# A change to a kernel

A Trainium2 kernel in raw Bass. Each change is traced through the code before it is run; then its result is given, and at the end why.

## The inputs

From the reference program:

~~~python
D_MODEL = 1024
BATCH = 1
SEQ = 256
DEPTH = 2
N_GROUPS = 4
GROUP_W = D_MODEL // N_GROUPS
EPS = 1e-6
MLSTM_HEADS = 4
MLSTM_DH = GROUP_W // MLSTM_HEADS
MLSTM_CONV = 4
MLSTM_CHUNK = 64
MLA_HEADS = 4
MLA_NOPE = 64
MLA_ROPE = 32
MLA_V = GROUP_W // MLA_HEADS
MLA_Q_RANK = 192
MLA_KV_RANK = 128
ROPE_BASE = 10000.0
Q_BLOCK = 128
GLA_HEADS = 4
GLA_DK = GROUP_W // (2 * GLA_HEADS)
GLA_DV = GROUP_W // GLA_HEADS
GLA_GATE_RANK = 16
GLA_TAU = 16.0
GLA_CHUNK = 64
CONV_CH = GROUP_W
CONV_WIDTH = 31
D_FF = 256 * ((8 * D_MODEL // 3 + 255) // 256)
N_EXPERTS = 8
TOP_K = 2
MOE_BLOCK = 256
N_DENSE = (DEPTH + 1) // 2
N_MOE = DEPTH // 2
IN_SPLITS = (
    2 * MLSTM_HEADS * MLSTM_DH,
    MLSTM_HEADS * MLSTM_DH,
    MLSTM_HEADS * MLSTM_DH,
    2 * MLSTM_HEADS,
    MLA_Q_RANK,
    MLA_KV_RANK,
    MLA_ROPE,
    GLA_HEADS * GLA_DK,
    GLA_HEADS * GLA_DK,
    GLA_HEADS * GLA_DV,
    GLA_HEADS * GLA_DV,
    GLA_GATE_RANK,
    2 * CONV_CH,
)
~~~

## The kernel

This version passes the check below. Parts that the changes do not touch are left out, as marked.

~~~python
import math
from contextlib import ExitStack
import numpy as np
import concourse.bass as bass
from concourse import mybir
F32 = mybir.dt.float32
F32R = mybir.dt.float32r
I32 = mybir.dt.int32
U32 = mybir.dt.uint32
ALU = mybir.AluOpType
ACT = mybir.ActivationFunctionType
AX_X = mybir.AxisListType.X
LN_EXP = "natural_log_exp_and_others"
P = 128
# ... lines 15 to 18 left out
SPLIT = 3
# ... lines 20 to 34 left out
N_IN = len(IN_ORDER)
# ... lines 36 to 44 left out
N_OUT = 4
# ... lines 46 to 88 left out
    at = RING_PLACE[v]
# ... lines 90 to 98 left out
    def done(self, ins):
        self.n += 1
        ins.then_inc(self.sem, 1)
    def wait(self, lag=0):
        if self.n > lag:
            self.eng.wait_ge(self.sem, self.n - lag)
def build(nc, x, positions, norm1_g, w_in, mlstm_conv_w, mlstm_conv_b, mlstm_gate_b,
# ... lines 106 to 109 left out
    DEPTH, D, _ = w_in.shape
    S = x.shape[1]
    TT = S // P
    KD = D // P
# ... lines 114 to 116 left out
    E = moe_w_gate.shape[1]
# ... lines 118 to 121 left out
    LAYER_PIECES = [0, N_IN + N_OUT + N_FFN]
    MOE0 = LAYER_PIECES[1] + N_IN + N_OUT
# ... lines 124 to 126 left out
    def sb(name, shape, dt=F32, where=ctx):
        return where.enter_context(nc.sbuf_tensor(name, shape, dt))
    with ctx:
# ... lines 130 to 160 left out
        ident = sb("ident", [P, P])
# ... lines 162 to 181 left out
        before = sb("before", [P, P])
# ... lines 183 to 186 left out
        with ExitStack() as part:
            sel = sb("sel", [P, TT, P], F32, part)
            selT = sb("selT", [P, TT, P], F32, part)
        ctx.enter_context(nc.sbuf_tensor("keep_ln", [P, 2, 256], F32))
        router = sb("router", [P, KD, E])
# ... lines 192 to 211 left out
        rstd = sb("rstd", [P, TT, 4])
# ... lines 213 to 252 left out
        with ExitStack() as part:
# ... lines 254 to 268 left out
            ident_r = sb("ident_r", [P, P], F32R, part)
            mask_kr = sb("mask_kr", [P, P], F32R, part)
# ... lines 271 to 277 stand in the diff
            sg = sb("sg", [P, TT, WIDE], F32, part)
            hid = sb("hid", [P, TT, WIDE], F32, part)
# ... lines 280 to 282 left out
            zeros = sb("zeros", [P, D], F32, part)
        with ExitStack() as part:
            rank_slot = sb("rank_slot", [P, PIECE], F32, part)
            raw_slots = sb("raw_slots", [P, 2, PIECE], F32, part)
            with ExitStack() as norms:
                norm_sq = sb("norm_sq", [P, D], F32, norms)
            fin_g = sb("fin_g", [P, D], F32, part)
            size_f = 4 * (1024 + 1024 + 4096 + 1024 - 96)
        ctx.enter_context(nc.sbuf_tensor("keep_b", [P, max(size_b, size_f) // 4 + 96], F32))
        with ExitStack() as part:
            with ExitStack() as rows:
                yrows = sb("yrows", [P, D], F32, rows)
                xrows = sb("xrows", [P, D], F32, rows)
            u32 = sb("u32", [P, KD, S], F32, part)
            spare = sb("spare", [P, KD, S], F32, part)
# ... lines 298 to 303 stand in the diff
            keys = sb("keys", [P, TT, JOBS + 1], F32, part)
            wts = sb("wts", [P, TT, JOBS], F32, part)
# ... lines 306 to 316 left out
            jobs_f = sb("jobs_f", [P, OVER + 1], F32, part)
            jobs_i = sb("jobs_i", [P, OVER + 1], I32, part)
# ... lines 319 to 324 stand in the diff
        with ExitStack() as part:
            low_raw = sb("low_raw", [P, SPLIT, PIECE], F32, part)
        low = sb("low", [P, SPLIT, PIECE], F32R)
        tokens_d = nc.dram_tensor("token_rows", [S, D], F32, kind="Internal").ap()
        tokens_q = tokens_d.rearrange("r (q d) -> (r q) d", q=4)
        xrows_q = xrows[:, :].rearrange("p (j d) -> p j d", j=4)
        ones_at = [part[:, 768:1024].rearrange("p (t n) -> p t n", t=TT) for part in (yrows, xrows)]
# ... lines 332 to 343 stand in the diff
        OUT_BANKS = (3, 6, 7, 5)
        SCATTER_BANKS = (0, 1, 2, 3)
# ... lines 346 to 352 left out
        DENSE_ACC = ((2, 3), (5, 6))
        ACC_BANKS = (5, 6)
# ... lines 355 to 361 stand in the diff
        sems = {}
        for name in (
                "x0_in", "x1_in", "ident_ready", "pos_in", "stage_zero", "norm1_in", "rows_in", "gateb_in", "ln_in", "moe_in", "ukv_in",
                "consts", "cols_tr", "cols_ready", "ang_ready", "b_half",
                "high_ready", "low_ready", "piece_used",
                "h_ready", "rstd_ready", "un_ready", "norm_tr", "uth_ready", "utl_ready",
# ... lines 368 to 374 left out
                "p_tr", "pT_ready", "pv_ready", "y_a", "ga_ready", "gs_ready", "go_ready",
# ... lines 376 to 382 stand in the diff
                "scat_ready", "added", "scaled_ready", "row_ready", "tokens_written", "places_ready", "ones_ready", "rows_added", "out_ready", "end_moved",
# ... lines 384 to 389 left out
        moe_slots = [ring[:, v, :] for v in MOE_SLOTS] + [low_raw[:, i, :] for i in range(SPLIT)] + [raw_slots[:, i, :] for i in range(2)] + [un_slot[:, :], rank_slot[:, :]]
        moe_loaded, moe_slots = in_place(moe_loaded), in_place(moe_slots)
        def bc(ap, shape):
            return ap.to_broadcast(shape)
# ... lines 394 to 502 left out
        def _(sp):
            def load(n, dst_src):
                if BEFORE_OF[n] is not None:
                    sp.wait_ge(s["low_ready"], BEFORE_OF[n] + 1)
                assert len(dst_src) == 2
                for dst, src in dst_src:
                    sp.dma_start(dst, src).then_inc(loaded[SLOT_OF[n]], 16)
# ... lines 510 to 529 left out
            def load_ffn(n0, l, wg, wu, wd):
                for i, (kind, c) in enumerate(FFN_ORDER):
                    n = n0 + i
                    if i == EARLY:
                        sp.wait_ge(*mixers_done(l))
# ... lines 535 to 550 left out
            for t in range(TT):
                sp.dma_start(h[:, t, :], x[0, t * P:(t + 1) * P, :]).then_inc(s[f"x{t}_in"], 16)
            for p in range(N_IN):
                if p == 4:
                    sp.wait_ge(s["rows_in"], 16 * 11)
# ... lines 556 to 563 left out
            def expert(e, j):
# ... lines 565 to 567 left out
                for p, (kind, i) in enumerate(MOE_ORDER):
                    g = N_FFN * j + p
                    if not isinstance(j, int):
                        if p >= RING:
                            sp.wait_ge(s["piece_used"], used_of(j, p - RING))
                    elif g >= DEEP:
                        sp.wait_ge(s["piece_used"], MOE0 + g - DEEP + 1)
                    elif RING_PLACE[g] < RING:
                        for freed, count in SLOT_FREED.get(MOE_SLOTS[RING_PLACE[g]], ()):
                            sp.wait_ge(s[freed], count)
                        sp.wait_ge(s["low_ready"], BEFORE_OF[MOE0 + RING_PLACE[g]] + 1)
                    elif RING_PLACE[g] < RING + SPLIT:
                        sp.wait_ge(s["piece_used"], MOE0 - SPLIT + RING_PLACE[g] - RING + 1)
                    elif RING_PLACE[g] < RING + SPLIT + 2:
                        sp.wait_ge(*mixers_done(1))
# ... lines 583 to 588 stand in the diff
                        src = wd[256 * i:256 * i + 256, :].rearrange("(p s) n -> p (s n)", s=2)
                    else:
                        src = (wu if kind == "u" else wg)[:, 0, PIECE * i:PIECE * i + PIECE]
                    if isinstance(j, int) and g == N_JOBS * N_FFN - 1:
                        sp.dma_start(dst[:, 0:D], src[:, 0:D]).then_inc(moe_loaded[place_of(j, p)], 16)
                        sp.dma_start(dst[:, D:2 * D], src[:, D:2 * D]).then_inc(s["end_moved"], 16)
                    else:
                        sp.dma_start(dst, src).then_inc(moe_loaded[place_of(j, p)], 16)
# ... lines 597 to 604 stand in the diff
            sp.wait_ge(s["jobs_ready"], 2)
            n_over = sp.value_load(jobs_i[0:1, OVER:OVER + 1], min_val=0, max_val=OVER)
            with sp.If(n_over > 0):
                with sp.Fori(E, n_over + E) as j:
                    sp.wait_ge(s["piece_used"], used_of(j - 1, N_FFN - 1))
                    expert(sp.value_load(jobs_i[0:1, bass.ds(j - E, 1)], min_val=0, max_val=E - 1), j)
            sp.wait_ge(s["out_ready"], 2)
            sp.dma_start(out[0, 0:P, :], h[:, 0, :]).then_inc(s["end_moved"], 16)
            sp.wait_ge(s["out_ready"], 3)
            sp.dma_start(out[0, P:2 * P, 512:D], h[:, 1, 512:D]).then_inc(s["end_moved"], 16)
            sp.wait_ge(s["end_moved"], 16 * 4)
        @block.gpsimd
        def _(pool):
# ... lines 618 to 644 left out
            rows = lambda i, n: stage[i:i + n, 0, :]
# ... lines 646 to 658 left out
            for l in range(DEPTH):
                pool.dma_start(gate_b[:, l, :], bc(mlstm_gate_b[l:l + 1, :], [P, 8])).then_inc(s["gateb_in"], 16)
# ... lines 661 to 690 left out
            for l in range(DEPTH):
# ... lines 692 to 728 left out
                if l == 0:
                    pool.dma_start(router[:, :, :], moe_router[0].rearrange("(k p) e -> p k e", p=P)).then_inc(s["moe_in"], 16)
# ... lines 731 to 733 left out
                for i, src in enumerate((conv_ln_g, conv_ln_b)):
                    pool.dma_start(ln_gb[:, i, :], bc(src[l:l + 1, :], [P, 256])).then_inc(s["ln_in"], 16)
# ... lines 736 to 779 left out
                if l == 0:
# ... lines 781 to 783 left out
                    pool.dma_start(slots_d.rearrange("(p e) c -> p (e c)", e=E), zeros[:, :]).then_inc(s["tokens_in"], 16)
            pool.wait_ge(*mixers_done(1))
            for j in range(E):
# ... lines 787 to 797 stand in the diff
            for k, w in enumerate((w1, w2)):
                chain.done(pool.tensor_copy(pairs[:, :, k, 0], w[:, :]))
                chain.done(pool.tensor_copy(pairs[:, :, k, 2], tokcode[:, :]))
            chain.wait()
            for t in range(TT):
# ... lines 803 to 814 stand in the diff
            chain.done(pool.tensor_copy(by_slot[:, 2, :], table[:, :, 0]))
            chain.done(pool.tensor_scalar(twin_t[0:64, :], table[0:64, :, 2], -1.0, float(S), ALU.mult, ALU.add))
            chain.done(pool.tensor_copy(twin_w[0:64, :], table[0:64, :, 0]))
            chain.done(pool.tensor_scalar(pair_slot[0:64, 0, :], table[0:64, :, 2], -1.0, float(S), ALU.mult, ALU.add))
            chain.done(pool.tensor_copy(pair_slot[0:64, 1, :], table[0:64, :, 0]))
            chain.wait()
            for r in range(3):
                for q in range(4):
                    chain.done(pool.tensor_copy(by_part[32 * q:32 * q + 32, r, :, :], by_slot[32 * r:32 * r + 32, :, :]))
# ... lines 824 to 833 left out
            def gather_rows(n):
                if n > 1:
                    pool.wait_ge(s["xT_tr"], n - 1)
                else:
                    pool.wait_ge(s["first_T"], 2)
                chain.done(pool.memset(xrows_q[:, 0:chunks_of(n), :], 0.0))
                chain.wait()
                for r in range(chunks_of(n)):
                    pool.indirect_dma_start(xrows_q[:, r, :], None, tokens_q[:, :], bass.IndirectOffsetOnAxis(quad_idx[:, r, n:n + 1], 0),
                                            bounds_check=4 * S - 1, oob_is_err=False).then_inc(s["tokens_in"], 16)
# ... lines 844 to 846 left out
        def _(act):
            chain = Chain(act, s["act_chain"])
            def split_high(n, width=PIECE):
                act.wait_ge(loaded[SLOT_OF[n]], 32 * FILL_OF[n])
                if n >= SPLIT:
                    act.wait_ge(s["piece_used"], n - SPLIT + 1)
                act.activation(high[:, n % SPLIT, 0:width], slot(n)[:, 0:width], ACT.Copy).then_inc(s["high_ready"], 1)
            def tile_rstd(t, k=None, squares=un, halves=False):
                if halves:
                    for i in range(2):
                        act.wait_ge(s["h_ready"], 4 * k + 2 * t + i + 1)
# ... lines 858 to 862 left out
                else:
                    if k is not None:
                        act.wait_ge(s["h_ready"], 4 * k + 2 * t + 2)
# ... lines 866 to 870 left out
                act.activation(rstd[:, t, 0:1], lnv[:, t, 0:1], ACT.Exp, scale=-0.5).then_inc(s["rstd_ready"], 1)
# ... lines 872 to 875 left out
            def tile_gains(k, first, t, banks, steps=range(4)):
                for g in steps:
                    act.wait_ge(s["norm_tr"], steps_before(k) + 4 * t + g + 1)
                    for i in range(2):
                        kd = 2 * g + i
# ... lines 881 to 883 left out
            def gains_of(k, first, at, g, b):
                act.wait_ge(s["norm_tr"], steps_before(k) + at + 1)
                for i in range(2):
                    kd = 2 * g + i
# ... lines 888 to 905 left out
            def ffn(n0, start):
# ... lines 907 to 911 left out
                for c in range(CHUNKS):
# ... lines 913 to 915 left out
                    act.wait_ge(s["piece_used"], n0 + at + 1)
# ... lines 917 to 928 left out
            for l in range(DEPTH):
# ... lines 930 to 932 left out
                def used(name):
                    act.wait_ge(s["piece_used"], n0 + IN_AT[name] + 1)
                def tiles2(name, w):
                    return bank[Z_BANK[name]][:, 0:TT * w].rearrange("p (t n) -> p t n", t=TT)
                if l:
# ... lines 938 to 945 left out
                    act.wait_ge(s["piece_used"], n - SPLIT + 1)
                    act.activation(high[:, n % SPLIT, 0:PIECE // 2], slot(n)[:, 0:PIECE // 2], ACT.Copy).then_inc(s["b_half"], 1)
                    tile_gains(3 * l, NORM1 + KD * l, 1, START_BANKS[l])
                    act.activation(high[:, n % SPLIT, PIECE // 2:], slot(n)[:, PIECE // 2:], ACT.Copy).then_inc(s["high_ready"], 1)
# ... lines 950 to 970 left out
                else:
                    act.wait_ge(s["tokens_in"], ZEROED)
# ... lines 973 to 1135 left out
                if l == 0:
# ... lines 1137 to 1140 left out
                    tile_gains(3 * l + 2, NORM2 + KD * l, 1, SPLIT_BANKS)
                    for t in range(TT):
                        tile_rstd(t, 0)
                    act.preload_act_table(ACT.Silu)
                    act.wait_ge(s["rstd_ready"], 4)
                    ffn(DENSE0, start=3)
            def u32_out(t):
                act.wait_ge(s["norm_tr"], steps_before(5) + 2 * t + 1)
                act.activation(u32[:, 0:4, t * P:(t + 1) * P], bank[ROUTE_BANKS[t][0]][:, :].rearrange("p (k n) -> p k n", k=4),
                               ACT.Copy).then_inc(s["u32_act"], 1)
            act.wait_ge(s["utl_ready"], steps_before(5))
# ... lines 1152 to 1174 stand in the diff
            last.then_inc(s["egap_ready"], 1)
            act.preload_act_table(ACT.Silu)
            def results(n):
# ... lines 1178 to 1181 left out
                act.wait_ge(s["piece_used"], N_FFN * n + MOE0)
                if j in HALF_JOBS:
                    for i in range(2):
                        at = slice(i * 256, (i + 1) * 256)
# ... lines 1186 to 1189 left out
            def silu_bank(j, b, last):
                if b < last:
                    act.wait_ge(s["bank_done"], ends_before(j) + (b + 1))
                else:
                    act.wait_ge(s["piece_used"], used_of(j, SEGS - 1))
# ... lines 1195 to 1210 left out
            def x_out(x, n):
                for k in range(4):
                    last = act.activation(x[:, k, 0:n], bank[5][:, k * n:(k + 1) * n], ACT.Copy, scale=gains[:, k:k + 1])
                last.then_inc(s["x_act"], 1)
# ... lines 1215 to 1225 left out
            def half(j, kind="plain"):
                if kind == "over":
# ... lines 1228 to 1230 left out
                    for t in range(TT):
                        act.dma_start(over_x[:, t, :], tokens_d.rearrange("(t p) d -> t p d", t=TT)[t, :, :]).then_inc(moe_loaded[DEEP - 2], 16)
# ... lines 1233 to 1247 left out
            def finish(n):
                act.preload_act_table_set(LN_EXP)
                act.wait_ge(s["piece_used"], N_FFN * n + MOE0)
                act.activation(yrows[0:64, 0:512], bank[ACC_BANKS[0]][0:64, :], ACT.Copy, scale=wslot[0:64, :]).then_inc(s["yh_ready"], 1)
# ... lines 1252 to 1257 stand in the diff
                act.wait_ge(s["added"], 4 * n_jobs - (4 * E - 1 - i))
                at = slice(half * 512, (half + 1) * 512)
                chain.done(act.activation(squares[:, t, at], h[:, t, at], ACT.Square, accum_out=ss[:, t, half:half + 1]))
                chain.wait()
                if half == 0:
                    chain.done(act.activation(ss[:, t, 0:1], ss[:, t, 0:1], ACT.Copy, scale=1.0 / D, bias=EPS))
                else:
                    chain.done(act.activation(lnv[:, t, 0:1], ss[:, t, 1:2], ACT.Ln, bias=ss[:, t, 0:1], scale=1.0 / D))
                    chain.wait()
                    act.activation(rstd[:, t, 0:1], lnv[:, t, 0:1], ACT.Exp, scale=-0.5).then_inc(s["rstd_ready"], 1)
            act.wait_ge(s["rstd_ready"], 10)
# ... lines 1269 to 1273 left out
        def _(dve):
            chain = Chain(dve, s["dve_chain"])
            def split_low(n, width=PIECE):
                dve.wait_ge(s["high_ready"], n + 1)
                to = low[:, n % SPLIT, :]
                dve.tensor_tensor(to[:, 0:width], slot(n)[:, 0:width],
                                  high[:, n % SPLIT, 0:width].bitcast(F32), ALU.subtract).then_inc(s["low_ready"], 1)
            def normalize(l, t):
                dve.wait_ge(s["rstd_ready"], 4 * l + t + 1)
                for i in range(2):
                    at = slice(i * 512, (i + 1) * 512)
                    dve.tensor_scalar(un[:, t, at], h[:, t, at], rstd[:, t, 0:1], None, ALU.mult).then_inc(s["un_ready"], 1)
            def tile_gains(k, first, t, banks, steps=range(4)):
                for g in steps:
                    dve.wait_ge(s["uth_ready"], steps_before(k) + 4 * t + g + 1)
                    for i in range(2):
                        kd = 2 * g + i
# ... lines 1291 to 1295 left out
            def gains_of(k, first, at, g, b):
                dve.wait_ge(s["uth_ready"], steps_before(k) + at + 1)
                for i in range(2):
                    kd = 2 * g + i
# ... lines 1300 to 1303 left out
            def ffn(n0, scale, start):
# ... lines 1305 to 1309 left out
                for c in range(CHUNKS):
# ... lines 1311 to 1325 left out
                    last.then_inc(s["hTl_ready"], 1)
            def add_half(t, half, b, sem, value):
                dve.wait_ge(s[sem], value)
                dst = h[:, t, half * 512:(half + 1) * 512]
                dve.tensor_tensor(dst, bank[b][:, :], dst, ALU.add).then_inc(s["h_ready"], 1)
# ... lines 1331 to 1334 left out
            for l in range(DEPTH):
# ... lines 1336 to 1338 left out
                def used(name):
                    dve.wait_ge(s["piece_used"], n0 + IN_AT[name] + 1)
# ... lines 1341 to 1345 left out
                    add_tile(1, DENSE_ACC[1], "piece_used", DENSE0 + N_FFN)
# ... lines 1347 to 1360 left out
                if l:
                    dve.wait_ge(s["moe_in"], 16)
                    dve.tensor_tensor(router[:, :, :], router[:, :, :], bc(cols[:, 0, NORM2 + KD:NORM2 + 2 * KD].unsqueeze(2), [P, KD, E]),
                                      ALU.mult).then_inc(s["router_ready"], 1)
                if l == 0:
                    split_in("l1")
                if l:
# ... lines 1368 to 1371 left out
                    dve.tensor_tensor(low[:, n % SPLIT, PIECE // 2:], slot(n)[:, PIECE // 2:],
                                      high[:, n % SPLIT, PIECE // 2:].bitcast(F32), ALU.subtract).then_inc(s["low_ready"], 1)
# ... lines 1374 to 1411 left out
                dve.tensor_tensor(gb[:, :, :], zl[:, :, 0:8], bc(gate_b[:, l:l + 1, :], [P, TT, 8]), ALU.add).then_inc(s["gates_in"], 1)
# ... lines 1413 to 1468 left out
                dve.tensor_tensor(y[:, :, 256:512].rearrange("p t (h n) -> p t h n", h=HEADS),
                                  bank[7][:, :].rearrange("p (t h n) -> p t h n", t=TT, h=HEADS),
                                  bc(psums[:, :, :].unsqueeze(3), [P, TT, HEADS, DH]), ALU.mult).then_inc(s["y_a"], 1)
# ... lines 1472 to 1540 left out
                if l == 0:
                    add_tile(*out_tiles[0])
                    tile_gains(3 * l + 2, NORM2 + KD * l, 0, SPLIT_BANKS)
# ... lines 1544 to 1546 left out
                    tile_gains(3 * l + 2, NORM2 + KD * l, 1, SPLIT_BANKS)
                    dve.wait_ge(s["rstd_ready"], 4)
                    ffn(DENSE0, rstd, 2)
                else:
                    add_tile(*out_tiles[0])
            def u32_out(t):
# ... lines 1553 to 1564 stand in the diff
                chain.wait()
                chain.done(dve.tensor_copy(idf[:, t, :], idx8[:, t, :]))
                chain.wait()
                chain.done(dve.tensor_tensor(oh[:, t, :, :], bc(iota[:, 0:E].unsqueeze(1), [P, 2, E]),
                                             bc(idf[:, t, 0:2].unsqueeze(2), [P, 2, E]), ALU.is_equal))
                chain.wait()
# ... lines 1571 to 1581 stand in the diff
            chain.done(dve.scalar_tensor_tensor(out=rank1[:, :, :], in0=bank[2][:, 0:TT * E].rearrange("p (t e) -> p t e", t=TT), scalar=1.0,
                                                in1=routed[:, :, :].bitcast(F32), op0=ALU.add, op1=ALU.mult))
# ... lines 1584 to 1586 left out
            dve.wait_ge(s["rstd_ready"], 6 + TT)
            for t in range(TT):
                last = dve.tensor_scalar(slots_of(sel[:, t, 0:96]), ranks_of(iota[:, 0:96]), keys[:, t, 0:1], rstd[:, t, 0:1], ALU.is_equal, ALU.mult)
# ... lines 1590 to 1592 left out
            def route_weights():
                dve.wait_ge(s["over_ready"], 1)
                dve.wait_ge(s["egap_ready"], 1)
# ... lines 1596 to 1711 left out
            def tokens_turned(n):
                dve.wait_ge(s["tokens_in"], 16 * before_of(n + 1, chunks_of) - 16 * chunks_of(0) + SLOTTED)
                if n > 1:
                    dve.wait_ge(s["piece_used"], used_of(n - 2, 2 * SEGS - 1))
# ... lines 1716 to 1719 left out
                dve.tensor_tensor(x, x, bc(gains[:, :].unsqueeze(2), [P, KD, 32 * r]), ALU.mult).then_inc(s["xT_tr"], 1)
            def x_out(x, n):
                dve.tensor_tensor(x[:, 4:8, 0:n], bank[6][:, 0:4 * n].rearrange("p (k n) -> p k n", k=4),
                                  bc(gains[:, 4:8].unsqueeze(2), [P, 4, n]), ALU.mult).then_inc(s["x_dve"], 1)
            def gated(j, b, last):
# ... lines 1725 to 1727 left out
                else:
                    dve.wait_ge(s["piece_used"], used_of(j, 2 * SEGS - 1))
# ... lines 1730 to 1733 left out
            def finish(n):
                dve.wait_ge(s["selT_ready"], n - (E - 1))
                dve.wait_ge(s["piece_used"], N_FFN * n + MOE0)
# ... lines 1737 to 1742 left out
            def slot_tokens(j):
# ... lines 1744 to 1748 left out
                for ones_, token in zip(ones_at, tokens):
                    for t in range(TT):
# ... lines 1751 to 1757 stand in the diff
                        at = slice(n_half * 512, n_half * 512 + 512)
                        last = dve.tensor_tensor(h[:, t, at], bank[SCATTER_BANKS[2 * t + n_half]][:, :], h[:, t, at], ALU.add)
# ... lines 1760 to 1786 left out
            dve.wait_ge(s["first_T"], 2)
# ... lines 1788 to 1804 left out
            dve.wait_ge(s["fin_in"], 16)
            dve.wait_ge(s["added"], 4 * n_jobs - (4 * E - 3))
            dve.tensor_tensor(scaled[:, :], h[:, 1, 0:512], fin_g[:, 0:512], ALU.mult).then_inc(s["scaled_ready"], 1)
            dve.wait_ge(s["added"], 4 * n_jobs - (4 * E - 4))
            for t, half in ((0, 0), (0, 1), (1, 1)):
                at = slice(half * 512, (half + 1) * 512)
                dve.wait_ge(s["rstd_ready"], 8 + t + 1)
# ... lines 1812 to 1814 left out
        def _(pe):
            owner = {}
            def claim(b, sem, value):
                if b in owner:
                    pe.wait_ge(*owner[b])
                owner[b] = (s[sem], value)
# ... lines 1821 to 1849 left out
            def ffn(n0, first_half, last_half):
                def products(kind, c, ts=range(TT)):
# ... lines 1852 to 1854 left out
                    for t in ts:
# ... lines 1856 to 1858 left out
                        for k in range(4):
                            kd = 4 * kh + k
# ... lines 1861 to 1865 left out
                    if TT - 1 in ts:
                        last.then_inc(s["piece_used"], 1)
                def down(c, half_of, ts=range(TT), fs=(0, 1)):
                    n = n0 + FFN_AT[(f"d{half_of}", c)]
                    pe.wait_ge(s["hTl_ready"], c + 1)
# ... lines 1871 to 1881 left out
                    if 1 in fs and TT - 1 in ts:
                        last.then_inc(s["piece_used"], 1)
# ... lines 1884 to 1903 left out
                for c in range(1, CHUNKS):
                    if c < LAST:
# ... lines 1906 to 1911 left out
                        pe.wait_ge(s["hTl_ready"], c)
# ... lines 1913 to 1934 left out
            pe.transpose(bank[7][:, 0:P], stage[:, 2, :], ident[:, :]).then_inc(s["cols_tr"], 1)
            for l in range(DEPTH):
# ... lines 1937 to 1945 left out
                def half(name, i, reader=None, ahead_of_last=None):
# ... lines 1947 to 1972 left out
                    if i == 1:
                        last.then_inc(s["piece_used"], 1)
# ... lines 1975 to 1977 left out
                def decays(pair):
# ... lines 1979 to 1985 left out
                    for hd in pair:
                        pe.matmul(bank[D_BANKS[hd]][:, :].rearrange("p (a n) -> p a n", a=2)[:, :, 0:P], ident_r[:, :],
                                  bc(mask_kr[:, :].unsqueeze(1), [P, 2, P]), start=False, stop=True).then_inc(s["x_ready"], 1)
# ... lines 1989 to 2028 left out
                def out_half(at, t, halves=(0, 1)):
# ... lines 2030 to 2042 left out
                    elif t == 1:
                        last.then_inc(s["piece_used"], 1)
# ... lines 2045 to 2052 left out
                if l == 0:
# ... lines 2054 to 2056 left out
                    pe.transpose(bank[4][:, P:2 * P], stage[:, 1, :], ident[:, :]).then_inc(s["cols_tr"], 1)
# ... lines 2058 to 2079 left out
                pe.transpose(bank[6][:, S + P:2 * S], zl[:, 1, 72:200], ident[:, :]).then_inc(s["cq_tr"], 1)
# ... lines 2081 to 2204 left out
                    tile_transposes(2, 0, h, "h_ready", 0, SPLIT_BANKS)
                    out_half(3, 1)
                    ffn(DENSE0,
                        first_half=lambda: tile_transposes(2, 1, h, "h_ready", 0, SPLIT_BANKS),
                        last_half=lambda: tile_transposes(3, 0, un, "un_ready", 4, START_BANKS[1]))
                else:
                    def spin(n):
                        pe.wait_ge(s["route_consts"], 1)
                        pe.wait_ge(*owner[0])
                        for _ in range(n):
                            pe.matmul(bank[0][:, :].rearrange("p (a n) -> p a n", a=4), before_r[:, :],
                                      bc(ones_r[:, :].unsqueeze(1), [P, 4, P]), start=True, stop=True)
                    def route_transposes(t):
                        for i, b in enumerate(ROUTE_BANKS[t]):
                            pe.wait_ge(s["h_ready"], 8 + 2 * t + i + 1)
                            claim(b, ("u32_act", "u32_dve")[i], t + 1)
                            for k in range(4):
                                last = pe.transpose(bank[b][:, k * P:(k + 1) * P], h[:, t, (4 * i + k) * P:(4 * i + k + 1) * P], ident[:, :])
# ... lines 2223 to 2250 stand in the diff
            pe.matmul(bank[2][:, 0:E], before_r[:, :], routed[:, 0, :], start=True, stop=True)
            spin(4)
            pe.matmul(bank[2][:, E:2 * E], ones_r[:, :], routed[:, 0, :], start=True, stop=False)
            pe.wait_ge(s["routed_ready"], 2)
            pe.matmul(bank[2][:, E:2 * E], before_r[:, :], routed[:, 1, :], start=False, stop=True).then_inc(s["rank_ready"], 1)
            claim(4, "over_ready", 1)
            for t in range(TT):
                last = pe.matmul(bank[4][:, 0:E], ones_r[:, :], routed[:, t, :], start=(t == 0), stop=(t == TT - 1))
# ... lines 2259 to 2272 stand in the diff
                pe.wait_ge(s["sel_ready"], n - (E - 3))
                pe.wait_ge(moe_loaded[DEEP - 2], 32 * n + (landed_before(DEEP - 2, N_JOBS * N_FFN) - 32 * (E - 1)))
                for half in range(2):
                    for t in range(TT):
                        last = pe.matmul(bank[5 + half][:, :], sel[:, t, :], over_x[:, t, half * 512:(half + 1) * 512],
                                         start=(t == 0), stop=(t == TT - 1))
                last.then_inc(s["gath_ready"], 1)
            def gathered_transposes(n):
                pe.wait_ge(s["xs_ready"], 2 * n - 2 * (E - 1))
                for kd in range(KD):
                    last = pe.transpose(bank[5 + kd // 4][:, (kd % 4) * P:(kd % 4 + 1) * P], xs[:, kd, :], ident[:, :])
                last.then_inc(s["xT_tr"], 1)
            def finish(n):
# ... lines 2286 to 2289 left out
                for t, n_half in LAST_ORDER:
                    rows = slice(64 * n_half, 64 * n_half + 64)
                    o = bank[SCATTER_BANKS[2 * t + n_half]][:, :]
                    pe.matmul(o, selT[rows, t, :], yrows[rows, 0:512], start=True, stop=True).then_inc(s["scat_ready"], 1)
            def rows_to_tokens(j, turn):
# ... lines 2295 to 2300 left out
                if turns_of(j) == 1:
                    for t in range(TT):
                        for n in range(2):
                            rows = slice(64 * n, 64 * n + 64)
                            last = pe.matmul(out_(t, n)[:, :], ones_at[0][rows, t, :], yrows[rows, 0:512], start=True, stop=True)
                elif turn < 2:
                    for r in range(2):
                        for n in range(2):
                            t, rows = r ^ turn, slice(64 * r + 32 * n, 64 * r + 32 * n + 32)
                            last = pe.matmul(out_(t, n)[:, :], ones_at[0][rows, t, :], yrows[rows, 0:512], start=turn == 0, stop=False)
                else:
                    for q in range(4):
                        t, rows = (q + turn) % 2, slice(32 * q, 32 * q + 32)
# ... lines 2314 to 2328 left out
            def gates(j, kind, whole):
# ... lines 2330 to 2335 left out
                for n, (k, f, wide, sg) in enumerate(runs):
# ... lines 2337 to 2341 left out
                    if kind == "g" and k == 4 and sg == 0 and isinstance(j, int) and j == 0:
                        pe.wait_ge(s["x_dve"], 1)
# ... lines 2344 to 2352 left out
                    if n + 1 == len(runs) or runs[n + 1][1] // 8 > f // 8:
                        last.then_inc(s["piece_used"], 1)
# ... lines 2355 to 2361 left out
            def down(j, i, whole, waited, in_two=False):
# ... lines 2363 to 2384 left out
                last.then_inc(s["piece_used"], 1)
            def big(j):
                if j:
                    pe.wait_ge(s["xT_tr"], j)
                else:
                    pe.wait_ge(s["x_act"], 1)
# ... lines 2391 to 2403 left out
            def half(j, kind="plain"):
                if kind == "over":
# ... lines 2406 to 2409 left out
                    pe.wait_ge(s["x_act"], j - (E - 2))
                    pe.wait_ge(s["x_dve"], j - (E - 2))
# ... lines 2412 to 2448 left out
~~~

## The check

Each version is built for the chip and then run in the instruction-level simulator with its race detector on. The run must end, and the outputs must be finite and agree with the reference within bounds. A version can fail by a data race, a semaphore race, a deadlock, NaN or inf, wrong values, a read of memory that it has not written, or a refusal by the build. The simulator fills memory that was never written with NaN and refuses most reads of bytes that still belong to an earlier tile.

## Change 1, to the kernel above

~~~diff
--- before.py
+++ after.py
@@ -271,7 +271,7 @@
             mask_qr = sb("mask_qr", [P, P], F32R, part)
             size_b = 4 * (40 + 2048 + 2 * S + 4 * S + 2 * 260 + 400 + 352 + S + 2 * S + 512 + 512 + 3 * P)
         with ExitStack() as part:
-            logitsT = sb("logitsT", [E, TT, P], F32, part)
+            sb("pad_before", [P, S], F32, part)
             before_r = sb("before_r", [P, P], F32R, part)
             ones_r = sb("ones_r", [P, P], F32R, part)
         with ExitStack() as part:
@@ -298,6 +298,9 @@
         uTh = sb("uTh", [P, KD, S], F32R)
         uTl = sb("uTl", [P, KD, S], F32R)
         with ExitStack() as part:
+            with ExitStack() as rows:
+                turned = sb("turned", [P, TT, KD, P], F32, rows)
+                scaled_rows = sb("scaled_rows", [P, TT, D], F32, rows)
             scaled = sb("scaled", [P, 512], F32, part)
             act_out = sb("act_out", [P, 16 * P + 64], F32, part)
             hidT = sb("hidT", [P, 17, P], F32, part)
@@ -319,6 +322,7 @@
             by_slot = sb("by_slot", [P, 3, E], F32, part)
             by_part = sb("by_part", [P, 3, 3, E], F32, part)
             quad_idx = sb("quad_idx", [P, 3, E], U32, part)
+            table = sb("table", [P, E, 4], F32, part)
             pair_slot = sb("pair_slot", [P, 2, E], F32, part)
             pair_part = sb("pair_part", [P, 2, E], F32, part)
         high = sb("high", [P, SPLIT, PIECE], F32R)
@@ -332,12 +336,12 @@
         SLOT_ROW = P
         slots_d = nc.dram_tensor("slot_rows", [P * E, SLOT_ROW], F32, kind="Internal").ap()
         ZEROED = 16
-        SLOTTED = 272
+        SLOTTED = 288
         bank = [ctx.enter_context(nc.psum_tensor(f"bank{i}", [P, 512], F32)) for i in range(8)]
         NORM_BANKS = (0, 1, 4, 7)
         Z_BANK = {"b": 0, "a": 5, "mq": 5, "mk": 0, "gqk": 4}
         PAIR_BANKS = {"l": (2, 1), "rg": (6, 5), "vo": (0, 3)}
-        ROUTE_BANKS, LOGITS_BANKS, LOGITT_BANKS = ((0, 1), (4, 2)), (0, 1), (3, 6)
+        ROUTE_BANKS, LOGITS_BANKS = ((0, 1), (4, 2)), (3, 6)
         FUSE_ORDER = (1, 3, 0, 2)
         FUSE_DONE = ("y_a", "y_c", "y_m", "y_g")
         FUSE_BANKS = (5, 4, 0, 0)
@@ -355,7 +359,6 @@
         OWN_BANK = 7
         JOB_AT = (0, 1, 4, 5, 2, 6, 7, 3)
         xs = u32[:, :, P:2 * P]
-        table = u32[:, :, P:2 * P]
         xT = spare[:, :, P:2 * P]
         by_quad = xs.rearrange("p (b k) (q c) -> p q b k c", b=2, q=4)
         pairs = spare[:, 0:4, P:2 * P].rearrange("p (t k) c -> p t k c", t=TT)
@@ -376,7 +379,7 @@
                 "osq_ready", "gss_ready", "grd_ready", "y_g", "conf_tr", "bn_ready", "conf_rstd",
                 "conf_n", "conf_ln", "conf_sig", "y_c", "out_half",
                                 "silu_ready", "hid_ready", "hid_tr", "hTh_ready",
-                "hTl_ready", "logit_ready", "router_ready", "route_consts", "logit_mm", "lt_ready", "first_T", "x_act", "x_dve", "egap_ready", "routed_ready",
+                "hTl_ready", "router_ready", "route_consts", "logit_mm", "turned_ready", "first_T", "x_act", "x_dve", "egap_ready", "routed_ready",
                 "rank_ready", "jobs_ready", "key_copied", "u32_act", "u32_dve", "over_ready", "group_ready", "xs_ready", "tokens_in", "xT_tr", "sel_ready", "selT_tr", "wcol_ready",
                 "bank_done", "fin_in",
                 "gath_ready", "selT_ready", "yh_ready", "yl_ready",
@@ -583,6 +586,8 @@
                     elif RING_PLACE[g] < RING + SPLIT + 3:
                         sp.wait_ge(s["p_tr"], 3 * DEPTH)
                     else:
+                        sp.wait_ge(s["rstd_ready"], 8)
+                        sp.dma_start(fin_g[:, :], bc(final_norm_g.rearrange("(a d) -> a d", a=1), [P, D])).then_inc(s["fin_in"], 16)
                         sp.wait_ge(s["first_T"], 1)
                     dst = moe_slot(j, p)
                     if kind == "d":
@@ -597,8 +602,6 @@
             def expert_of(j):
                 return sp.value_load(order_i[0:1, j:j + 1], min_val=0, max_val=E - 1)
             expert(0, 0)
-            sp.wait_ge(s["rstd_ready"], 8)
-            sp.dma_start(fin_g[:, :], bc(final_norm_g.rearrange("(a d) -> a d", a=1), [P, D])).then_inc(s["fin_in"], 16)
             sp.wait_ge(s["jobs_ready"], 1)
             for j in range(1, E):
                 expert(expert_of(j), j)
@@ -787,11 +790,20 @@
                 pool.memset(job_at[:, j:j + 1], float(JOB_AT[j]))
                 last = pool.memset(job_cap[:, j:j + 1], 32.0 * chunks_of(j))
             last.then_inc(s["consts"], 1)
+            pool.wait_ge(s["h_ready"], 10)
+            pool.wait_ge(s["rstd_ready"], 7)
+            pool.wait_ge(s["piece_used"], MOE0 - SPLIT + 2)
+            for half in range(2):
+                at = slice(512 * half, 512 * half + 512)
+                chain.done(pool.tensor_scalar(scaled_rows[:, 0, at].rearrange("p (q k c) -> p q k c", q=2, k=KD),
+                                              h[:, 0, at].rearrange("p (q c k) -> p q k c", q=2, k=KD), rstd[:, 0, 0:1], None, ALU.mult))
+            chain.wait()
+            pool.dma_start(tokens_d.rearrange("(t p) d -> t p d", t=TT)[0, :, :], scaled_rows[:, 0, :]).then_inc(s["tokens_in"], 16)
             for q in range(4):
                 chain.done(pool.memset(quarter[32 * q:32 * q + 32, :], float(q)))
                 chain.wait()
-            pool.wait_ge(s["tokens_in"], ZEROED)
-            pool.wait_ge(s["tokens_written"], 16 * TT)
+            pool.wait_ge(s["tokens_in"], ZEROED + 16)
+            pool.wait_ge(s["tokens_written"], 16)
             chain.done(pool.memset(pairs[:, :, :, :], 0.0))
             chain.wait()
             pool.wait_ge(s["places_ready"], 1)
@@ -803,12 +815,12 @@
                 for k in range(2):
                     pool.indirect_dma_start(slots_d[:, :], bass.IndirectOffsetOnAxis(place[:, t, k:k + 1], 0), pairs[:, t, k, :], None,
                                             bounds_check=P * E - 1, oob_is_err=False).then_inc(s["tokens_in"], 16)
-            pool.wait_ge(s["tokens_in"], ZEROED + 16 * 2 * TT)
+            pool.wait_ge(s["tokens_in"], ZEROED + 16 + 16 * 2 * TT)
             by_rank = slots_d.rearrange("(r b a e) c -> r a b e c", r=4, b=8, a=4)
             for r in range(3):
                 for a in range(4):
                     at = 32 * r + 8 * a
-                    pool.dma_start(table[at:at + 8, :, 0:4], by_rank[r, a, :, :, 0:4]).then_inc(s["tokens_in"], 16)
+                    pool.dma_start(table[at:at + 8, :, :], by_rank[r, a, :, :, 0:4]).then_inc(s["tokens_in"], 16)
             pool.wait_ge(s["tokens_in"], SLOTTED)
             chain.done(pool.tensor_scalar(by_slot[:, 0, :], table[:, :, 2], -4.0, float(4 * S), ALU.mult, ALU.add))
             chain.done(pool.tensor_scalar(by_slot[:, 1, :], table[:, :, 2], -1.0, float(S), ALU.mult, ALU.add))
@@ -1152,23 +1164,19 @@
             act.activation(before_r[:, :], before[:, :], ACT.Copy)
             act.activation(ones_r[:, :], ones[:, 0:P], ACT.Copy).then_inc(s["route_consts"], 1)
             tile_rstd(0, 2, norm_sq[:, :])
+            def turn_half(t, half):
+                act.wait_ge(s["h_ready"], 8 + 2 * t + half + 1)
+                at = slice(64 * half, 64 * half + 64)
+                act.activation(turned[:, t, :, at], h[:, t, 512 * half:512 * half + 512].rearrange("p (n k) -> p k n", k=KD),
+                               ACT.Copy).then_inc(s["turned_ready"], 1)
             u32_out(0)
+            act.wait_ge(s["piece_used"], MOE0 - SPLIT + 1)
+            for half in range(2):
+                turn_half(0, half)
+            turn_half(1, 0)
             u32_out(1)
+            turn_half(1, 1)
             tile_rstd(1, 2, norm_sq[:, :])
-            by_row = tokens_d.rearrange("(t p) (b c) -> t p b c", t=TT, c=P)
-            for t, turned in enumerate((xT, table)):
-                act.wait_ge(s["h_ready"], 8 + 2 * t + 2)
-                act.wait_ge(s["rstd_ready"], 6 + t + 1)
-                if t == 0:
-                    act.wait_ge(s["piece_used"], MOE0)
-                else:
-                    act.wait_ge(s["logit_mm"], TT)
-                quads = turned.rearrange("p (q b) (k c) -> p b q k c", b=2, c=32)
-                feats = h[:, t, :].rearrange("p (q c b k) -> p b q k c", q=4, c=32, b=2)
-                for b in range(2):
-                    chain.done(act.activation(quads[:, b], feats[:, b], ACT.Copy, scale=rstd[:, t, 0:1]))
-                chain.wait()
-                act.dma_start(by_row[t, :, :, :], turned).then_inc(s["tokens_written"], 16)
             act.wait_ge(s["over_ready"], 1)
             for t in range(TT):
                 last = act.activation(egap[:, t:t + 1], gap[:, t:t + 1], ACT.Exp, scale=rstd[:, t, 0:1])
@@ -1252,6 +1260,14 @@
             act.wait_ge(s["first_T"], 1)
             act.wait_ge(s["moe_in"], 32)
             x_out(x_of(0), 96)
+            act.wait_ge(s["first_T"], 2)
+            act.activation(scaled_rows[:, 1, :].rearrange("p (q k c) -> p q k c", q=4, k=KD),
+                           turned[:, 1, :, :].rearrange("p k (q c) -> p q k c", q=4), ACT.Copy, scale=rstd[:, 1, 0:1]).then_inc(s["turned_ready"], 1)
+            act.wait_ge(s["turned_ready"], 5)
+            act.dma_start(tokens_d.rearrange("(t p) d -> t p d", t=TT)[1, :, :], scaled_rows[:, 1, :]).then_inc(s["tokens_written"], 16)
+            act.preload_act_table(ACT.Silu)
+            act.wait_ge(s["tokens_written"], 16)
+            act.wait_ge(s["tokens_in"], ZEROED + 16)
             n_jobs = jobs(act, big, half, finish)
             squares = spare[:, :, :].rearrange("p (t k) n -> p t (k n)", t=TT)
             for i, (t, half) in enumerate(LAST_ORDER):
@@ -1553,12 +1569,9 @@
                 dve.wait_ge(s["norm_tr"], steps_before(5) + 2 * t + 2)
                 dve.tensor_copy(u32[:, 4:8, t * P:(t + 1) * P],
                                 bank[ROUTE_BANKS[t][1]][:, :].rearrange("p (k n) -> p k n", k=4)).then_inc(s["u32_dve"], 1)
-            def logits_out(t):
+            def route(t):
                 dve.wait_ge(s["logit_mm"], t + 1)
-                dve.tensor_copy(logitsT[:, t, :], bank[LOGITS_BANKS[t]][0:E, 0:P]).then_inc(s["lt_ready"], 1)
-            def route(t):
-                dve.wait_ge(s["logit_ready"], t + 1)
-                lg = bank[LOGITT_BANKS[t]][:, 0:E]
+                lg = bank[LOGITS_BANKS[t]][:, 0:E]
                 chain.done(dve.max(top8[:, t, :], lg))
                 chain.wait()
                 chain.done(dve.max_index(idx8[:, t, :], top8[:, t, :], lg))
@@ -1571,11 +1584,9 @@
                 dve.tensor_tensor(routed[:, t, :], oh[:, t, 0, :], oh[:, t, 1, :], ALU.add).then_inc(s["routed_ready"], 1)
             u32_out(0)
             add_half(1, 0, OUT_BANKS[2], "out_half", 4)
-            logits_out(0)
             add_half(1, 1, OUT_BANKS[3], "piece_used", MOE0)
             u32_out(1)
             route(0)
-            logits_out(1)
             route(1)
             chain.done(dve.tensor_tensor(gap[:, :], top8[:, :, 1], top8[:, :, 0], ALU.subtract))
             dve.wait_ge(s["rank_ready"], 1)
@@ -1751,7 +1762,7 @@
                         last = dve.tensor_scalar(ones_[:, t, :], iota[:, :], token[:, j - 1:j], float(-P * t), ALU.subtract, ALU.is_equal)
                 last.then_inc(s["ones_ready"], 1)
             def add_rows(j):
-                dve.wait_ge(s["tokens_written"], 16 * TT)
+                dve.wait_ge(s["tokens_written"], 16)
                 dve.wait_ge(s["scat_ready"], turns_before(j + 1))
                 for t in range(TT):
                     for n_half in range(2):
@@ -2223,28 +2234,21 @@
                             last.then_inc(s["norm_tr"], 1)
                     def logits(t):
                         b = LOGITS_BANKS[t]
-                        claim(b, "lt_ready", t + 1)
+                        claim(b, "routed_ready", t + 1)
                         pe.wait_ge(s["u32_act"], t + 1)
                         for k in range(KD):
                             if k == 4:
                                 pe.wait_ge(s["u32_dve"], t + 1)
-                            last = pe.matmul(bank[b][0:E, 0:P], router[:, k, :], u32[:, k, t * P:(t + 1) * P], start=(k == 0), stop=(k == KD - 1))
+                            last = pe.matmul(bank[b][:, 0:E], u32[:, k, t * P:(t + 1) * P], router[:, k, :], start=(k == 0), stop=(k == KD - 1))
                         last.then_inc(s["logit_mm"], 1)
-                    def logits_transpose(t):
-                        b = LOGITT_BANKS[t]
-                        pe.wait_ge(s["lt_ready"], t + 1)
-                        claim(b, "routed_ready", t + 1)
-                        pe.transpose(bank[b][:, 0:E], logitsT[:, t, :], ident[0:E, 0:E]).then_inc(s["logit_ready"], 1)
                     pe.wait_ge(s["router_ready"], 1)
                     route_transposes(0)
                     out_half(3, 1, (0,))
                     logits(0)
                     out_half(3, 1, (1,))
-                    logits_transpose(0)
                     route_transposes(1)
                     logits(1)
                     spin(1)
-                    logits_transpose(1)
             pe.wait_ge(s["route_consts"], 1)
             pe.wait_ge(s["routed_ready"], 1)
             claim(2, "sel_ready", 1)
@@ -2259,14 +2263,14 @@
             last.then_inc(s["rank_ready"], 1)
             spin(3)
             pe.wait_ge(s["h_ready"], 12)
-            by_k = h[:, :, :].rearrange("q t (p k) -> q t k p", k=KD)
+            pe.wait_ge(s["turned_ready"], 4)
             pe.wait_ge(s["sel_ready"], 1)
             for i, (b, out_) in enumerate(((5, "x_act"), (6, "x_dve"))):
                 claim(b, out_, 1)
                 for k in range(4):
                     kd = 4 * i + k
                     for t in range(TT):
-                        last = pe.matmul(bank[b][:, k * 96:(k + 1) * 96], by_k[:, t, kd, :], sel[:, t, 0:96],
+                        last = pe.matmul(bank[b][:, k * 96:(k + 1) * 96], turned[:, t, kd, :], sel[:, t, 0:96],
                                          start=(t == 0), stop=(t == TT - 1))
                 last.then_inc(s["first_T"], 1)
             def gather(n):
~~~

### Trace

1. The hunks, in order.
- `logitsT` becomes `pad_before` [P, S]: 1024 bytes per partition before and after.
- New `turned` [P, TT, KD, P] and `scaled_rows` [P, TT, D], each in an inner scope `rows`, ahead of `scaled`, `act_out`, `hidT`.
- New `table` [P, E, 4], no longer a view of `u32`.
- `SLOTTED` 272 to 288; `LOGITS_BANKS` (3, 6).
- Semaphores `logit_ready`, `lt_ready` go, `turned_ready` comes.
- SP: the `fin_g` DMA moves into the last `else` of `expert`.
- Pool: writes `scaled_rows[:, 0]`, stores tile 0 of `tokens_d` on `tokens_in`; waits renumbered; the table load writes `table[at:at + 8, :, :]`.
- ACT: four `turn_half` copies; old token stores removed; tile 1 stored after `x_out`.
- DVE: `route` reads the logits bank directly; `add_rows` waits 16.
- PE: logits operands swapped; first gather reads `turned`.

2. `tokens_in`. Zeroing 16, tile 0 store 16, scatters 16·2·2 = 64, table loads 12·16 = 192: total 288 = `SLOTTED`. The old total was 272, which agrees. The scatter wait is 16 + 16 + 64 = 96. Can `wait_ge(tokens_in, ZEROED + 16)` on Pool be met by other increments? Only two DMAs are issued on it by then, and ACT's `wait_ge(s["tokens_in"], ZEROED)` in layer 1 precedes the `rstd_ready` 7 that Pool waits for before the new store. On Pool the count is exact.

3. ACT's `act.wait_ge(s["tokens_in"], ZEROED + 16)` comes after `tokens_written` 16. The scatters are issued only after Pool itself has seen 32, so any value from 32 up implies that the tile 0 store has landed. This wait is sound.

4. `tokens_written` now has one DMA, so 16 is its final value. Is there a cycle? Pool waits for it before `memset(pairs)`; ACT issues it after `first_T` 2 and `turned_ready` 5. `first_T` needs `sel_ready` 1, `h_ready` 12, `turned_ready` 4, all from DVE and ACT. `sel` needs `rstd_ready` 8 from `tile_rstd(1, 2, ...)`, which is earlier on ACT. ACT also waits on `moe_in` 32 and `over_ready`, as before; their producers are partly left out. The printed lines show no cycle.

5. `turned_ready`: `turn_half` (0,0), (0,1), (1,0), (1,1) give 1 to 4 with `h_ready` waits 9, 10, 11, 12. PE waits for 4, ACT's scaled copy makes 5. `turned[:, t, k, 64·half + n]` = `h[t, 512·half + 8n + k]`, so `turned[t, k, p]` = `h[t, 8p + k]`, the old `by_k`. All 128 columns of each k are written.

6. Layout of the rows. Old: output index q·256 + b·128 + k·32 + c took feature q·256 + c·8 + b·4 + k, that is index q·256 + k8·32 + c from feature q·256 + c·8 + k8. Pool: `(q k c)` from `(q c k)`, q = 2 per half, c = 32, the same map. ACT: `turned[1, k, q·32 + c]` = `h[8(32q + c) + k]` = feature q·256 + 8c + k. Both match, and both scale by `rstd[:, t, 0:1]`. Pool's operands are SBUF only.

7. Logits. `matmul(bank[b][:, 0:E], u32[:, k, tP:(t+1)P], router[:, k, :])` gives [128 tokens, 8], the shape the transpose gave. Order on PE: `out_half(3, 1, (0,))` to bank 7, `logits(0)` to bank 3 = `OUT_BANKS[0]`, bank 5, `logits(1)` to bank 6 = `OUT_BANKS[1]`. `route_transposes(0)` waited for `h_ready` 9 and 10, the adds out of banks 3 and 6, so both are free. `claim(b, "routed_ready", t + 1)` protects them for the next user. DVE's `route(0)` reads bank 3 while PE writes 4, 2, 6.

8. What bytes do the new tiles take? The scope opens right after `uTl` and closes before `high`, `low_raw` and `low`, so it overlays `high`. PIECE is 2048 floats by the DMA `dst[:, D:2 * D]`, so a `high` slot is 8 KiB. `turned` is 8 KiB at offset 0, on `high[:, 0]`; `scaled_rows` is 8 KiB at offset 8 KiB, on `high[:, 1]`. The guards are `piece_used` MOE0 − 2 for `turned` and MOE0 − 1 for `scaled_rows`, which free pieces MOE0 − 3 and MOE0 − 2. These fit slots 0 and 1 if MOE0 mod 3 = 0. N_IN and N_FFN are left out, so this cannot be computed. `N_OUT = 4` and the last piece being `out_half(3, …)` leave MOE0 − 1 in the third slot, still in use until MOE0, which neither tile touches under that reading.

9. `rows` closes before `scaled`, so `scaled` (2 KiB), `act_out` (8448 bytes, to 10496) and `hidT` (8704 bytes, to 19200) overlay both new tiles. Who writes them first? `act_out` and `hidT` belong to `jobs`. ACT enters `jobs` only after `first_T` 2, `turned_ready` 5, `tokens_written` 16 and `tokens_in` 32, so its own writes are ordered. DVE's `gated` waits on `bank_done` or `piece_used` from PE in the printed branch, and PE's `big(0)`, in the printed lines, waits only for `x_act` 1 and `x_dve` 1, which come before ACT's scaled copy. Whether a DVE write to `act_out` follows ACT's silu is on lines left out. A gate needs the silu output, yet no printed line shows that wait.

10. The small tiles after `hidT` (`keys`, `wts`) keep their offsets from 19200 up, above the 16384 of `rows`. `table` adds 128 bytes and shifts only `pair_slot`, `pair_part`. They lie over the third `high` slot and are written after `places_ready`.

11. `table`. The loads write partitions `at = 32r + 8a`, r = 0..2, a = 0..3: first 0–7, middle 40–47, last 88–95. Partitions 96–127 get no DMA. The reads are `table[:, :, 2]` twice and `table[:, :, 0]` into `by_slot[:, 0..2, :]`, over all 128 partitions. In the old code `table` was a view of `u32[:, :, P:2 * P]`, written on all 128 partitions by `u32_out(1)` and by the turned copy. Now `table` is a new tensor, and no hunk adds a memset or any write to partitions 96–127. Those bytes still hold what `high` left there. The simulator refuses most reads of bytes that still belong to an earlier tile. The later `by_part` copies use only `by_slot[32 * r:32 * r + 32]`, r < 3, so values would not suffer, but the read itself is issued.

12. `fin_g`. The `else` must run once for `fin_in` 16; how many ring places reach it depends on `RING_PLACE`, left out. `moe_slots` ends with `un_slot`, `rank_slot`, and the preceding branch takes RING + SPLIT + 2, leaving one place. It keeps its `rstd_ready` 8 wait, which orders it after `norm_sq`.

13. Removed ACT block: its waits on `logit_mm` TT and `piece_used` MOE0 guarded writes to `u32` and `spare` that no longer occur there. Pool's `memset(pairs)` in `spare` now follows `first_T` 2 through `tokens_written`.

14. Weighing. Counts, layouts and banks close. The overlay in steps 8 and 9 rests on unseen lines and is only possible as a race. The read of `table` partitions 96–127 in `pool.tensor_scalar(by_slot[:, 0, :], table[:, :, 2], ...)` happens on every schedule, right after `SLOTTED`. The forecast is a refusal of that read as bytes never written under `table`.

Verdict before the run: it reads memory that it has not written, or goes out of bounds (chance of passing: 10 in 100).

### Result

The version read memory that it had not written, or went out of bounds.

~~~text
RuntimeError: Attempt to read data for sbuf tensor table (id: 168) accessed memory that's potentially conflicting with
  - high (line 128, 
~~~

## Trying a fix

Step 11 found this fault. The message's sbuf tensor `table` (id 168) conflicts with `high` (line 128; the text is cut there): partitions 96 to 127 have no writer. A repair can fill them; that keeps every `by_slot` row written, also for readers possibly left out.

~~~diff
--- before.py
+++ after.py
@@ -822,4 +822,6 @@
                     at = 32 * r + 8 * a
                     pool.dma_start(table[at:at + 8, :, :], by_rank[r, a, :, :, 0:4]).then_inc(s["tokens_in"], 16)
+            chain.done(pool.memset(table[96:P, :, :], 0.0))
+            chain.wait()
             pool.wait_ge(s["tokens_in"], SLOTTED)
             chain.done(pool.tensor_scalar(by_slot[:, 0, :], table[:, :, 2], -4.0, float(4 * S), ALU.mult, ALU.add))
~~~

The twelve loads cover partitions 0 to 95 and the memset covers 96 to 127, so all three full reads find written bytes. The two sets are disjoint, and `chain.wait()` orders the memset before the reads. No space or DMA count changes. The memset overwrites old `high` bytes at the point where the loads already do so. The remaining risk is a hidden race in the overlay of `turned` and `scaled_rows`, whose later users are partly left out. Chance of passing: 82 in 100.

The patched version passed the check.

The run confirms that giving partitions 96 to 127 of `table` a writer closes the refusal, and no race or wrong value showed behind it; the patched version was not run on a chip. The memset cures the fault and gives up only one more Pool instruction and a `chain.wait()`. The three full reads were another place to mend: the printed `by_part` copies need no `by_slot` row past 95. Readers on left-out lines are a guess of the try.

## Why change 1 failed

The deciding rule is the checker's: most reads of bytes that still belong to an earlier tile are refused, whether or not the values matter later. The message names the tensors, not the instruction; the first `tensor_scalar` into `by_slot[:, 0, :]` is the likely one. The same reads passed before because `u32_out(1)` and the turned copy had written the old view on all partitions. In the printed code no `by_part` copy takes the stale rows, so on those lines the checker alone objects (not run on a chip).

The trace in hindsight. Step 11 decided it, on the overlay that steps 8 and 10 set out. The last sentence of step 7 is wrong about two banks: on DVE `route(0)` follows `u32_out(1)`, which waits for the transposes into banks 4 and 2, so of the three only bank 6 can be written during that read. Step 10's "written after `places_ready`", if meant for all the small tiles it lists, does not hold for `keys`, which DVE reads to make `sel`, ahead of `first_T` and so of the `tokens_written` count that Pool waits for first. Step 9 puts both `x_act` 1 and `x_dve` 1 before ACT's scaled copy. That holds for `x_act`, which the same engine raises earlier, but no printed line orders `x_dve` 1 before the copy. In step 12 the branch just before the `else` tests `RING + SPLIT + 3`, not `RING + SPLIT + 2`; that branch takes the place of `un_slot`, and the one place left is that of `rank_slot`, if `MOE_SLOTS` has RING entries. None of these slips bears on the failure.

The patched version keeps `turned`, `scaled_rows`, their `piece_used` guards and the moved `fin_g` load, so in the simulator the doubts of steps 4, 8, 9 and 12 are settled: no cycle, no race on the overlay, `fin_in` met.

Steps 4, 9 and 12 rested on left-out lines. Step 8 inferred PIECE = 2048 and assumed MOE0 mod 3 = 0; step 10's "third `high` slot" rests on that inference and on sizes not printed.

To carry over. When a view of an already written tensor becomes a tensor of its own, list the partitions and columns its writers cover and compare them with every read, above all the full-range `[:, ...]` reads that the old tensor's writes had covered.
